# A change to a kernel

A Trainium2 kernel in raw Bass. Each change is traced through the code before it is run; then its result is given, and at the end why.

## The inputs

From the reference program:

~~~python
D_MODEL = 1024
BATCH = 1
SEQ = 1024
DEPTH = 2
DEC_BATCH = 1
DEC_SEQ = 32
PAST_LEN = 512
CHUNK = 64
QBLK = 128
PLE_DIM = 256
ROPE_THETA = 500000.0
EPS = 1e-6
NEG_INF = -1e30
A_HEADS = 8
A_DH = 64
A_WIDTH = A_HEADS * 2 * A_DH
A_ROT = A_DH // 4
B_HEADS = 16
B_DH = 64
B_WIDTH = B_HEADS * B_DH
N_A = (DEPTH + 1) // 2
N_B = DEPTH // 2
kernel_name = 'hybrid_diffattn_stickbreak_stream_step'
_drawn_inputs = setup_inputs
def setup_inputs(seed: int = 0) -> dict:
    key = jax.random.key(seed)
    ks = jax.random.split(key, 24)
    f32 = jnp.float32
    def nrm(k, shape, scale=1.0):
        return jax.random.normal(k, shape, f32) * scale
    return {
        'x_prompt': nrm(ks[0], (BATCH, SEQ, D_MODEL)),
        'x_sample': nrm(ks[1], (DEC_BATCH, DEC_SEQ, D_MODEL)),
        'cache_a_k': nrm(ks[2], (N_A, DEC_BATCH, PAST_LEN, A_HEADS, 2, A_DH)),
        'cache_a_v': nrm(ks[3], (N_A, DEC_BATCH, PAST_LEN, A_HEADS, 2 * A_DH)),
        'cache_b_k': nrm(ks[4], (N_B, DEC_BATCH, PAST_LEN, B_HEADS, B_DH)),
        'cache_b_v': nrm(ks[5], (N_B, DEC_BATCH, PAST_LEN, B_HEADS, B_DH)),
        'p_prompt': nrm(ks[6], (DEPTH, BATCH, SEQ, PLE_DIM)),
        'p_sample': nrm(ks[7], (DEPTH, DEC_BATCH, DEC_SEQ, PLE_DIM)),
        'a_norm_g': 1.0 + nrm(ks[8], (N_A, D_MODEL), 0.02),
        'a_w_in': nrm(ks[9], (N_A, D_MODEL, 4 * A_WIDTH), D_MODEL ** -0.5),
        'a_lam_q1': nrm(ks[10], (N_A, A_DH), 0.1),
        'a_lam_k1': nrm(ks[11], (N_A, A_DH), 0.1),
        'a_lam_q2': nrm(ks[12], (N_A, A_DH), 0.1),
        'a_lam_k2': nrm(ks[13], (N_A, A_DH), 0.1),
        'a_subln_g': 1.0 + nrm(ks[14], (N_A, 2 * A_DH), 0.02),
        'a_w_out': nrm(ks[15], (N_A, A_WIDTH, D_MODEL), A_WIDTH ** -0.5),
        'b_norm_g': 1.0 + nrm(ks[16], (N_B, D_MODEL), 0.02),
        'b_w_in': nrm(ks[17], (N_B, D_MODEL, 4 * B_WIDTH), D_MODEL ** -0.5),
        'b_w_out': nrm(ks[18], (N_B, B_WIDTH, D_MODEL), B_WIDTH ** -0.5),
        'ple_w_proj': nrm(ks[19], (DEPTH, PLE_DIM, D_MODEL), PLE_DIM ** -0.5),
        'ple_w_gate': nrm(ks[20], (DEPTH, D_MODEL, D_MODEL), D_MODEL ** -0.5),
        'final_norm_g': 1.0 + nrm(ks[21], (D_MODEL,), 0.02),
    }
def setup_inputs(seed=0):
    import zlib
    import numpy as np
    out = dict(_drawn_inputs(seed))
    spreads = {}
    factors = {'a_norm_g': 2.985,
     'a_lam_q1': 8.0,
     'a_subln_g': 7.198,
     'b_norm_g': 8.066,
     'final_norm_g': 7.545,
     'cache_a_v': 2.882,
     'cache_b_k': 2.742,
     'a_lam_q2': 3.006}
    for name, (base, spread) in spreads.items():
        noise = np.random.default_rng([zlib.crc32(name.encode()), seed]).standard_normal(out[name].shape)
        drawn = base * np.exp(spread * noise) if base else spread * noise
        out[name] = __import__('jax').numpy.asarray(drawn.astype(out[name].dtype))
    for name, factor in factors.items():
        out[name] = (out[name] * factor).astype(out[name].dtype)
    return out
~~~

## The kernel

This version passes the check below. Parts that the changes do not touch are left out, as marked.

~~~python
import math
from contextlib import ExitStack
import numpy as np
import concourse.bass as bass
from concourse import mybir
F32 = mybir.dt.float32
F32R = mybir.dt.float32r
ACT = mybir.ActivationFunctionType
ALU = mybir.AluOpType
AX = mybir.AxisListType
P = 128
D = 1024
KT = D // P
SEQ, DEC, PAST = 1024, 32, 512
ROWS = SEQ + DEC
NT = SEQ // P
PADDED = SEQ + P
GROUPS = D // P
DH = 64
STAGES = 4
PB = PAST // P
# ... lines 22 to 25 left out
QC = 512
# ... lines 27 to 29 left out
CHUNKS = [(0, QC), (QC, QC), (SEQ, DEC)]
TILES = [(t, P) for t in range(NT)] + [(NT, DEC)]
OUT_SLOTS = STAGES * QC // D
CREDIT = 1
class Count:
    def __init__(self, per, r):
        self.per, self.r, self.seen = per, r, {}
    def nth(self, x, k):
        return self.r * self.per[x] + k + CREDIT
    def before(self, x):
        return self.nth(x, 0)
    def all(self, x):
        return self.nth(x, self.per[x])
# ... lines 43 to 45 left out
def semaphores(nc, ctx, name, per):
    made = {x: nc.alloc_semaphore(f"{name}_{x}") for x in per}
    sems = list(made.values())
# ... lines 49 to 53 left out
def start_credits(eng, S):
    for sem in S.values():
        eng.sem_inc(sem, CREDIT)
def three(pe, out, a, b, start, stop, **kw):
    pairs = [(a[0], b[0]), (a[1], b[0]), (a[0], b[1])]
    for n, (x, y) in enumerate(pairs):
        last = pe.matmul(out, x, y, start=start and n == 0, stop=stop and n == 2, **kw)
    return last
def out_weights(h, part, k):
    return h[part][:, :, :].rearrange("p k n -> p (k n)")[:, k * D:(k + 1) * D]
def norm_phase(nc, top, name, x_in, gain, ident, h, w_in, stage):
    with ExitStack() as ctx:
        sb = lambda n, s, dt=F32: ctx.enter_context(nc.sbuf_tensor(f"{name}_{n}", s, dt))
# ... lines 67 to 74 left out
        per = {"gain": 16, "x_even": 16, "x_odd": 16, "sum": 2, "log": 2, "rstd": 2, "h": 2,
            "turned": 2, "high": 2, "low": 2, "staged": 16, "fill": 1}
        S = semaphores(nc, ctx, name, per)
# ... lines 78 to 94 left out
        def _(sp):
# ... lines 96 to 105 left out
        def _(act):
# ... lines 107 to 118 left out
            def high(at, t, u, n):
                act.wait_ge(S["turned"], at.nth("turned", u + 1))
                act.activation(h[0][:, :, bass.ds(t * P, n)], ps[:, u, :, 0:n], ACT.Copy).then_inc(S["high"], 1)
            rounds(act, statistics, high)
        @block.vector
        def _(dve):
# ... lines 125 to 127 left out
            def scale(at, t, u, n):
                dve.wait_ge(S["rstd"], at.nth("rstd", u + 1))
                if after_first(t):
                    dve.wait_ge(S["low"], at.nth("low", u - 1))
                dve.scalar_tensor_tensor(out=hn[0:n, u, :], in0=xt[0:n, u, :], scalar=rstd[0:n, u:u + 1],
                                         in1=gb[0:n, :], op0=ALU.mult, op1=ALU.mult).then_inc(S["h"], 1)
            def low(at, t, u, n):
                dve.wait_ge(S["high"], at.nth("high", u + 1))
                cols = bass.ds(t * P, n)
                dve.tensor_tensor(h[1][:, :, cols], ps[:, u, :, 0:n], h[0][:, :, cols].bitcast(F32),
                                  ALU.subtract).then_inc(S["low"], 1)
            dve.wait_ge(S["gain"], 16 + 1)
            rounds(dve, scale, low)
        @block.tensor
        def _(pe):
            def turn(at, t, u, n):
                pe.wait_ge(S["h"], at.nth("h", u + 1))
                if after_first(t):
                    pe.wait_ge(S["low"], at.nth("low", u - 1))
# ... lines 147 to 150 left out
def attention_layer(nc, top, name, h, w_in, k_past, v_past, k_out, v_out, o_dram, w_out, consts, stage, core):
    ident = consts["ident"]
    with ExitStack() as ctx:
        sb = lambda n, s, dt=F32: ctx.enter_context(nc.sbuf_tensor(f"{name}_{n}", s, dt))
        pb = lambda n, s: ctx.enter_context(nc.psum_tensor(f"{name}_{n}", s, F32))
        w = [sb("w_high", [P, KT, QC], F32R), sb("w_low", [P, KT, QC], F32R)]
        tok = sb("tok", [P, NT + 1, 3 * P])
        qk = [sb("qk_high", [P, 2, PADDED], F32R), sb("qk_low", [P, 2, PADDED], F32R)]
        kp = sb("kp", [P, PB, P])
        vp = sb("vp", [P, PB, P])
        kpt = [sb("kpt_high", [P, PAST], F32R), sb("kpt_low", [P, PAST], F32R)]
        gate = sb("gate", [P, ROWS])
        gtmp = sb("gtmp", [P, 2, QC])
        o = sb("o", [P, ROWS])
        pj = pb("pj", [P, 3, 512])
        acc = pb("acc", [P, 512])
        sc = pb("sc", [P, 4, 512])
        table = dict(past=32, w_high=KT, w_low=KT, tok_ready=9, pj_tok=9, turned=10, turned_high=10,
                     turned_low=10, tok_stored=64, g_ready=3, g_raw=3, g_clamped=3, g_exp=3, g_log=3,
# ... lines 170 to 173 left out
        table.update(out_high=0, out_low=0, **{f"out_loaded{k}": 0 for k in range(KT)})
        table.update(core.TABLE)
        S = semaphores(nc, ctx, name, table)
        rows_ready = core.ROWS
        B = dict(tok=tok, qk=qk, kpt=kpt, vp=vp, gate=gate, gtmp=gtmp, o=o, pj=pj, acc=acc, sc=sc,
# ... lines 179 to 187 left out
        def out_raw(k):
            slot = k % OUT_SLOTS
            return stage[:, :, :].rearrange("p s n -> p (s n)")[:, slot * D:(slot + 1) * D]
# ... lines 191 to 198 left out
        def _(sp):
# ... lines 200 to 203 left out
            def body(r, more):
# ... lines 205 to 216 left out
                else:
                    for k in range(KT):
                        if k == 0:
                            sp.wait_ge(S["w_low"], at.all("w_low"))
# ... lines 221 to 225 left out
                for c, (c0, cn) in enumerate(CHUNKS):
                    sp.wait_ge(S["o_ready"], at.next("o_ready"))
                    sp.dma_start(o_dram[bass.ds(r, 1), :, c0:c0 + cn].rearrange("o p n -> p (o n)"),
                                 o[:, c0:c0 + cn]).then_inc(S[f"o_stored{c}"], 16)
            def send_rows(r, at):
                sp.wait_ge(S[rows_ready], at.nth(rows_ready, 9))
                for n, out in ((1, k_out), (2, v_out)):
                    cols = slice(n * P, (n + 1) * P)
                    sp.dma_start(out[0:SEQ, bass.ds(r * P, P)].rearrange("(t p) f -> p t f", p=P),
                                 tok[:, 0:NT, cols]).then_inc(S["tok_stored"], 16)
                    sp.dma_start(out[SEQ:ROWS, bass.ds(r * P, P)],
# ... lines 237 to 241 left out
        def turned_bank(n):
            return (acc[:, :], sc[:, 3, :], sc[:, 1, :])[n % TURN_BANKS]
# ... lines 244 to 246 left out
        def _(act):
# ... lines 248 to 251 left out
            def body(r, more):
# ... lines 253 to 255 left out
                def turned_high(n):
                    act.wait_ge(S["turned"], at.next("turned"))
                    if n <= NT:
                        t, m = TILES[n]
                        out, src = qk[0][:, :, t * P:t * P + m], pair_of(n)[:, :, 0:m]
                    else:
                        out, src = kpt[0][:, :], turned_bank(n)
                    act.activation(out, src, ACT.Copy).then_inc(S["turned_high"], 1)
                def gate_raw(c):
                    c0, cn = CHUNKS[c]
                    act.wait_ge(S["g_ready"], at.next("g_ready"))
                    act.wait_ge(S["o_ready"], at.before("o_ready"))
                    act.activation(gate[:, c0:c0 + cn], pj[:, 2, 0:cn], ACT.Copy).then_inc(S["g_raw"], 1)
# ... lines 269 to 278 left out
                for t, n in TILES:
                    act.wait_ge(S["pj_tok"], at.next("pj_tok"))
                    act.activation(tok[0:n, t, 0:P], pj[0:n, t % 2, 0:P], ACT.Copy, scale=DH ** -0.5)
                    act.activation(tok[0:n, t, P:], pj[0:n, t % 2, P:3 * P], ACT.Copy).then_inc(S["tok_ready"], 1)
# ... lines 283 to 288 left out
                def next_weights(k):
                    if more:
                        if k == 0:
                            act.wait_ge(S["g_ready"], at.all("g_ready"))
                        split_w_high(act, r + 1, k)
                    else:
                        if k == 0:
                            act.wait_ge(S["g_ready"], at.all("g_ready"))
# ... lines 297 to 301 left out
        def _(dve):
# ... lines 303 to 305 left out
            dve.memset(qk[0][:, :, ROWS:].bitcast(F32), 0.0)
            dve.memset(qk[1][:, :, ROWS:].bitcast(F32), 0.0)
# ... lines 308 to 313 left out
            def body(r, more):
                at = Count(table, r)
                def turned_low(n):
                    dve.wait_ge(S["turned_high"], at.next("turned_high"))
                    if n <= NT:
                        t, m = TILES[n]
                        cols = slice(t * P, t * P + m)
                        out, sub, src = qk[1][:, :, cols], qk[0][:, :, cols], pair_of(n)[:, :, 0:m]
                    else:
                        out, sub, src = kpt[1][:, :], kpt[0][:, :], turned_bank(n)
                    dve.tensor_tensor(out, src, sub.bitcast(F32), ALU.subtract).then_inc(S["turned_low"], 1)
                def gate_clamp(c):
                    c0, cn = CHUNKS[c]
# ... lines 327 to 329 left out
                    dve.tensor_scalar(gtmp[:, c % 2, 0:cn], gate[:, c0:c0 + cn], -SOFT_MAX, None,
                                      ALU.max).then_inc(S["g_clamped"], 1)
                def gate_soft(c):
                    c0, cn = CHUNKS[c]
                    g = gtmp[:, c % 2, 0:cn]
                    dve.wait_ge(S["g_log"], at.next("g_log"))
                    dve.scalar_tensor_tensor(out=g, in0=gate[:, c0:c0 + cn], scalar=-1.0, in1=g, op0=ALU.mult,
                                             op1=ALU.max).then_inc(S["g_soft"], 1)
                for k in range(NT + 2):
                    turned_low(k)
# ... lines 340 to 349 left out
        def _(pool):
            pool.wait_ge(S["fill"], 1 + 1)
            def body(r, more):
                at = Count(table, r)
                def gate_product(c):
                    c0, cn = CHUNKS[c]
                    g = gate[:, c0:c0 + cn]
# ... lines 357 to 361 left out
        def _(pe):
            pe.wait_ge(S["fill"], 1 + 1)
            def body(r, more):
                at = Count(table, r)
                pe.wait_ge(S["w_low"], at.all("w_low"))
                pe.wait_ge(S[core.PJ_LEFT], at.before(core.PJ_LEFT))
                def project(t, n):
                    pe.wait_ge(S["tok_ready"], at.nth("tok_ready", t - 1))
                    rows = slice(t * P, t * P + n)
                    for k in range(KT):
                        last = three(pe, pj[0:n, t % 2, 0:3 * P], [x[:, k, rows] for x in h],
                                     [x[:, k, 0:3 * P] for x in w], k == 0, k == KT - 1)
                    last.then_inc(S["pj_tok"], 1)
                def turn(n):
                    if n == 0:
                        pe.wait_ge(S["o_ready"], at.before("o_ready"))
                    if n >= TURN_BANKS:
                        pe.wait_ge(S["turned_low"], at.nth("turned_low", n - TURN_BANKS + 1))
                    bank = turned_bank(n)
                    if n <= NT:
# ... lines 382 to 385 left out
                        for a in range(2):
                            last = pe.transpose(bank[:, a * P:a * P + m], tok[0:m, t, a * P:(a + 1) * P],
                                                ident[0:m, 0:m])
                    else:
                        pe.wait_ge(S["past"], at.nth("past", 32))
                        for b in range(PB):
                            last = pe.transpose(bank[:, b * P:(b + 1) * P], kp[:, b, :], ident[:, :])
# ... lines 393 to 397 left out
                def gate_project(c):
                    c0, cn = CHUNKS[c]
                    if c == 0:
                        pe.wait_ge(S[core.G_LEFT], at.before(core.G_LEFT))
                    else:
                        pe.wait_ge(S["g_raw"], at.nth("g_raw", c))
                    for k in range(KT):
                        last = three(pe, pj[:, 2, 0:cn], [x[:, k, 3 * P:] for x in w],
                                     [x[:, k, c0:c0 + cn] for x in h], k == 0, k == KT - 1)
                    last.then_inc(S["g_ready"], 1)
                turn(NT - 1)
                gate_project(0)
                turn(NT)
                turn(NT + 1)
                pe.wait_ge(S["tok_ready"], at.all("tok_ready"))
                core.tensor(pe, at, S, B, gate_project)
            groups(pe, body)
class DifferentialAttention:
    UNITS = [(qb * P, P, (qb + 1) * P) for qb in range(NT)] + [(SEQ, DEC, PAST + DEC)]
    CHUNK_END = {3: 0, 7: 1, 8: 2}
    GATE_AT = (0, 3, 4)
    ROWS, PJ_LEFT, G_LEFT = "rope", "moved", "rstd"
    TABLE = dict(rope=9, pool_link=9, scores=18, neg_max=18, probs=18, weights=9, w_turned=14, moved=14,
# ... lines 421 to 423 left out
    def memory(self, sb):
        return dict(p=([sb(f"p{u}0", [P, SEQ]) for u in range(3)], [sb(f"p{u}1", [P, SEQ]) for u in range(2)]),
                    wt=sb("wt", [P, NT, QC]), wt_sample=sb("wt_sample", [P, PB + 1, DEC]), mean=sb("mean", [P, P]), eps=sb("eps", [P, 1]),
# ... lines 427 to 431 left out
    def groups_of(self, u):
        if u == NT:
            return [(0, PB, P), (PB, 1, DEC)]
        return [(k, min(4, u + 1 - k), P) for k in range(0, u + 1, 4)]
    def scores_of(self, u, c, B):
        q0, n, nk = self.UNITS[u]
        first = self.bank_of(u) * 512
        return B["sc"][0:n, 2 * c:2 * c + 2, :].rearrange("p a n -> p (a n)")[:, first:first + nk]
# ... lines 440 to 443 left out
    def sums_bank(c, B):
        return B["sc"][:, 0, :] if c == 2 else B["acc"][:, :]
    @staticmethod
    def var_bank(c, B):
        return B["sc"][:, 1, :] if c == 2 else B["pj"][:, 2, :]
    def gpsimd(self, pool, at, S, B, gate_product):
        tok, ra = B["tok"], B["ra"]
        for t, n in TILES:
            pool.wait_ge(S["tok_ready"], at.next("tok_ready"))
            pool.wait_ge(S["rope"], at.nth("rope", t))
            x = tok[0:n, t, 0:2 * P].rearrange("p (c d) -> p c d", d=DH)
# ... lines 455 to 462 left out
    def tensor(self, pe, at, S, B, gate_project):
        sc, pj, acc, wt, p = B["sc"], B["pj"], B["acc"], B["wt"], B["p"]
        ring = [0]
        def score(u, c):
            q0, n, nk = self.UNITS[u]
            if u >= 4:
                pe.wait_ge(S["probs"], at.nth("probs", 2 * (u - 1) + c + 1))
            elif u >= 2:
                pe.wait_ge(S["probs"], at.nth("probs", 2 * (u - 2) + c + 1))
            else:
                pe.wait_ge(S["probs"], at.before("probs"))
                pe.wait_ge(S["turned_low"], at.nth("turned_low", NT + 1 if u else 1))
            if n < P:
                pe.sem_inc(S["pe_tick"], 1)
            f = slice(c * DH, (c + 1) * DH)
            keys = [([x[f, 0:PAST] for x in B["kpt"]], 0, PAST), ([x[f, 1, SEQ:ROWS] for x in B["qk"]], PAST, DEC)
                    ] if u == NT else [([x[f, 1, k:min(k + 512, nk)] for x in B["qk"]], k, min(512, nk - k))
                                       for k in range(0, nk, 512)]
            for rhs, k, kn in keys:
                last = three(pe, sc[0:n, 2 * c + self.bank_of(u) + k // 512, k % 512:k % 512 + kn],
                             [x[f, 0, q0:q0 + n] for x in B["qk"]], rhs, True, True)
            last.then_inc(S["scores"], 1)
        def turn_weights(u):
            q0, n, nk = self.UNITS[u]
            pe.wait_ge(S["weights"], at.nth("weights", u + 1))
            for k0, nb, rows in self.groups_of(u):
# ... lines 489 to 492 left out
                bank = pj[0:rows, ring[0] % 2, 0:nb * n].rearrange("p (b n) -> p b n", n=n)
                for b in range(nb):
                    k = (k0 + b) * P
                    last = pe.transpose(bank[:, b, :], p[0][u % 3][0:n, k:k + rows], B["ident"][0:n, 0:n])
                last.then_inc(S["w_turned"], 1)
                ring[0] += 1
        def values(c):
            c0, cn = CHUNKS[c]
            if c == 0:
                pe.wait_ge(S["turned_low"], at.all("turned_low"))
                pe.wait_ge(S["o_ready"], at.before("o_ready"))
            elif c == 1:
                pe.wait_ge(S["o_ready"], at.nth("o_ready", 1))
            else:
                pe.wait_ge(S["probs"], at.all("probs"))
            pe.wait_ge(S["moved"], at.nth("moved", sum(len(self.groups_of(u)) for u in range({0: 4, 1: 8, 2: 9}[c]))))
            out = self.sums_bank(c, B)
            if c == 2:
                for b in range(PB):
                    pe.matmul(out[:, 0:cn], B["vp"][:, b, :], B["wt_sample"][:, b, :], start=b == 0, stop=False)
                last = pe.matmul(out[:, 0:cn], B["tok"][0:DEC, NT, 2 * P:], B["wt_sample"][0:DEC, PB, :],
                                 start=False, stop=True)
            else:
                blocks = 4 * (c + 1)
                for b in range(blocks):
                    q = max(0, b * P - c0)
                    last = pe.matmul(out[:, q:], B["tok"][:, b, 2 * P:], wt[:, b, q:],
                                     start=b == 0, stop=b == blocks - 1)
            last.then_inc(S["pv"], 1)
        def variance(c):
            cn = CHUNKS[c][1]
            pe.wait_ge(S["squared"], at.next("squared"))
            if c == 0:
                pe.wait_ge(S["g_raw"], at.all("g_raw"))
            elif c == 1:
# ... lines 528 to 530 left out
        for u in range(NT + 1):
            for c in range(2):
                score(u, c)
            if u - 3 in self.CHUNK_END:
                values(self.CHUNK_END[u - 3])
            if u >= 2:
                turn_weights(u - 2)
            if u in self.GATE_AT[1:]:
                gate_project(self.GATE_AT.index(u))
# ... lines 540 to 542 left out
        values(1)
        turn_weights(NT)
        values(2)
        variance(1)
        variance(2)
    def scalar(self, act, at, S, B, next_weights, gate):
        p, sc, wt = B["p"], B["sc"], B["wt"]
        gate_raw, gate_log, gate_sigmoid = gate
        ring = [0]
        def probs(u, c):
            q0, n, nk = self.UNITS[u]
# ... lines 554 to 559 left out
        def move(u):
            q0, n, nk = self.UNITS[u]
            if u == 4:
                act.wait_ge(S["pv"], at.nth("pv", 1))
            off = q0 % QC
            for k0, nb, rows in self.groups_of(u):
                act.wait_ge(S["w_turned"], at.next("w_turned"))
                bank = B["pj"][0:rows, ring[0] % 2, 0:nb * n].rearrange("p (b n) -> p b n", n=n)
                out = B["wt_sample"][0:rows, k0:k0 + nb, :] if u == NT else wt[0:rows, k0:k0 + nb, off:off + n]
                act.activation(out, bank, ACT.Copy).then_inc(S["moved"], 1)
                ring[0] += 1
        def square(c):
            cn = CHUNKS[c][1]
            act.wait_ge(S["pv"], at.next("pv"))
            act.wait_ge(S["g_done"], at.all("g_done"))
            act.activation(B["gtmp"][:, c % 2, 0:cn], self.sums_bank(c, B)[:, 0:cn], ACT.Square).then_inc(S["squared"], 1)
        def norm(c):
            c0, cn = CHUNKS[c]
            act.wait_ge(S["var"], at.next("var"))
            act.wait_ge(S[f"o_stored{c}"], at.before(f"o_stored{c}"))
            r = B["o"][:, c0:c0 + cn]
# ... lines 581 to 583 left out
        for u in range(NT + 1):
# ... lines 585 to 588 left out
                probs(u, c)
            if 2 <= u < NT:
                move(u - 2)
            if u - 2 in self.GATE_AT:
                gate_sigmoid(self.GATE_AT.index(u - 2))
            if u - 1 in self.GATE_AT:
                gate_log(self.GATE_AT.index(u - 1))
            if u in self.GATE_AT[1:]:
                gate_raw(self.GATE_AT.index(u))
            if u in (5, 6):
                next_weights(2 * (u - 5))
                next_weights(2 * (u - 5) + 1)
            if u == NT:
                for k in range(4, KT):
                    next_weights(k)
            if u == 6:
                square(0)
            if u == 7:
                norm(0)
        square(1)
        move(NT)
        square(2)
        norm(1)
        norm(2)
    def vector(self, dve, at, S, B, next_weights, gate):
        sc, p, mx, nm, sums = B["sc"], B["p"], B["mx"], B["nm"], B["sums"]
        def maxima(u, c):
            q0, n, nk = self.UNITS[u]
            dve.wait_ge(S["scores"], at.next("scores"))
            s = self.scores_of(u, c, B)
            if u < NT:
                dve.memset(s[0:CHUNK, nk - CHUNK:nk], NEG).then_inc(S["dve_link"], 1)
                dve.wait_ge(S["dve_link"], at.next("dve_link"))
            dve.reduce_max(mx[0:n, u % 2, c:c + 1], s, AX.X).then_inc(S["dve_link"], 1)
            dve.wait_ge(S["dve_link"], at.next("dve_link"))
            dve.tensor_scalar(nm[0:n, u % 2, c:c + 1], mx[0:n, u % 2, c:c + 1], -1.0, None, ALU.mult).then_inc(S["neg_max"], 1)
        def combine(u):
            q0, n, nk = self.UNITS[u]
            dve.wait_ge(S["probs"], at.next("probs"))
            dve.wait_ge(S["probs"], at.next("probs"))
            s, a, b = sums[0:n, u % 2], p[0][u % 3][0:n, 0:nk], p[1][u % 2][0:n, 0:nk]
            dve.reciprocal(s, s).then_inc(S["dve_link"], 1)
            dve.wait_ge(S["dve_link"], at.next("dve_link"))
            dve.tensor_scalar(s[:, 1:2], s[:, 1:2], self.neg_lam[0:n, 0:1], None, ALU.mult).then_inc(S["dve_link"], 1)
            dve.wait_ge(S["dve_link"], at.next("dve_link"))
            dve.tensor_scalar(b, b, s[:, 1:2], None, ALU.mult).then_inc(S["dve_link"], 1)
            dve.wait_ge(S["dve_link"], at.next("dve_link"))
            dve.scalar_tensor_tensor(out=a, in0=a, scalar=s[:, 0:1], in1=b, op0=ALU.mult, op1=ALU.add).then_inc(S["weights"], 1)
        def finish(c):
            c0, cn = CHUNKS[c]
            out = B["o"][:, c0:c0 + cn]
            dve.wait_ge(S["rstd"], at.next("rstd"))
            dve.wait_ge(S["g_done"], at.nth("g_done", c + 1))
            dve.tensor_tensor(out, self.sums_bank(c, B)[:, 0:cn], out, ALU.mult).then_inc(S["dve_link"], 1)
            dve.wait_ge(S["dve_link"], at.next("dve_link"))
            dve.scalar_tensor_tensor(out=out, in0=out, scalar=self.gain[:, 0:1],
                                            in1=B["gate"][:, c0:c0 + cn], op0=ALU.mult, op1=ALU.mult).then_inc(S["o_ready"], 1)
        gate_clamp, gate_soft = gate
        for u in range(NT + 1):
            if u == NT:
                combine(u - 1)
                finish(0)
            for c in range(2):
                maxima(u, c)
            if 1 <= u < NT:
                combine(u - 1)
            if u - 2 in self.GATE_AT:
                gate_soft(self.GATE_AT.index(u - 2))
            if u - 1 in self.GATE_AT:
                gate_clamp(self.GATE_AT.index(u - 1))
            if u == 6:
                next_weights(0)
                next_weights(1)
        for k in range(2, 6):
            next_weights(k)
        combine(NT)
        next_weights(KT - 2)
        next_weights(KT - 1)
        finish(1)
        finish(2)
# ... lines 669 to 675 stand in the diff
    SN = SB * DEC
    ROWS, PJ_LEFT, G_LEFT = "tok_ready", "pv", "g_raw"
    DIAG = sum(c < 2 and b >= 4 * c for c, b, _ in UNITS)
    TABLE = dict(z=N, clamped=N, exp=N, log=N, soft=N, after=N, a=N, running=24 - 4, r_zero=2, dve_link=DIAG + 5)
    def __init__(self, masks):
        self.masks = masks
    def memory(self, sb):
        return dict(m=[sb(f"m{i}", [P, QC]) for i in range(3)], s=[sb(f"s{i}", [P, QC]) for i in range(4)],
                    a=[sb(f"a{i}", [P, QC]) for i in range(4)], r=sb("r", [P, 2, 2, QC]),
                    rs=sb("rs", [P, 2, PB, DEC]), hide=sb("hide", [P, P], F32R),
                    unit=sb("unit", [P, P], F32R))
    def prepare(self, dve, B):
        dve.tensor_scalar(B["hide"][:, :], self.masks["strict"][:, :], -1.0, -NEG, ALU.add, ALU.mult)
        dve.tensor_copy(B["unit"][:, :], B["ident"][:, :])
    def span(self, s):
        c, b, hd = self.UNITS[s]
        q = max(0, b * P - c * QC)
        return q, QC - q, b >= 4 * c
    def views(self, s, B):
        if self.UNITS[s][0] == 2:
            first = s % self.SLOTS
            assert first + 1 < self.SLOTS
# ... lines 698 to 704 stand in the diff
        return sum(self.UNITS[x][0] < 2 and self.UNITS[x][1] > 0 for x in range(s))
# ... lines 706 to 732 stand in the diff
            slot, _, sp, _ = self.views(s, B)
            add = dict(start=False, stop=True, skip_group_check=True)
            pe.wait_ge(S["soft"], at.nth("soft", s + 1))
            if c == 2:
                for hd in range(2):
                    pe.matmul(slot[:, hd, PB * DEC:], B["unit"][:, :], B["hide"][:, 0:DEC], **add)
                    pe.matmul(slot[:, hd, 0:PB * DEC], ones[:, :], B["rs"][:, hd].rearrange("p b n -> p (b n)"), **add)
                    last = pe.matmul(slot[:, hd, :], tri[:, :], sp[:, hd, :], **add)
            else:
                q, n, masked = self.span(s)
                if masked:
                    pe.matmul(slot[:, 0:P], B["unit"][:, :], B["hide"][:, :], **add)
                if b < 4 * c + 3:
                    pe.wait_ge(S["running"], at.nth("running", self.running_before(s - 1)))
                    pe.matmul(slot, ones[:, :], B["r"][:, c, hd, q:], **add)
                last = pe.matmul(slot, tri[:, :], sp, **add)
            last.then_inc(S["after"], 1)
        def values(s):
            c, b, hd = self.UNITS[s]
            a = B["a"][s % 4]
            pe.wait_ge(S["a"], at.nth("a", s + 1))
            if s in (0, self.last_of(0) + 1, self.last_of(1) + 1):
                if c == 0:
                    pe.wait_ge(S["turned_low"], at.all("turned_low"))
                    pe.wait_ge(S["o_ready"], at.before("o_ready"))
                else:
                    pe.wait_ge(S["o_ready"], at.nth("o_ready", c))
            if c == 2:
                for b in range(self.SB):
                    for hd in range(2):
                        f = slice(hd * DH, (hd + 1) * DH)
                        v = B["vp"][:, b, f] if b < PB else B["tok"][:, NT, 2 * P + hd * DH:2 * P + (hd + 1) * DH]
                        col = hd * self.SN + b * DEC
                        last = pe.matmul(acc[f, 0:DEC], v, a[:, col:col + DEC], start=b == 0,
                                         stop=b == PB, skip_group_check=True)
            else:
                q = self.span(s)[0]
                f = slice(hd * DH, (hd + 1) * DH)
                last = pe.matmul(acc[f, q:], B["tok"][:, b, 2 * P + hd * DH:2 * P + (hd + 1) * DH], a[:, q:],
# ... lines 772 to 786 stand in the diff
            if s < self.N:
                m = self.views(s, B)[1]
                act.wait_ge(S["clamped"], at.next("clamped"))
                act.activation(m, m, ACT.Exp).then_inc(S["exp"], 1)
                act.wait_ge(S["exp"], at.next("exp"))
                act.activation(m, m, ACT.Ln, bias=1.0).then_inc(S["log"], 1)
            if s >= 2:
                j = s - 2
                slot, _, _, a = self.views(j, B)
                act.wait_ge(S["after"], at.next("after"))
                act.activation(a, slot, ACT.Exp).then_inc(S["a"], 1)
            if s - 1 in self.GATE_AT:
                gate_raw(self.GATE_AT.index(s - 1))
            if s - 3 in self.GATE_AT:
                gate_log(self.GATE_AT.index(s - 3))
            if s - 5 in self.GATE_AT:
                gate_sigmoid(self.GATE_AT.index(s - 5))
            if s in self.WEIGHTS_AT:
                next_weights(self.WEIGHTS_AT.index(s))
    def vector(self, dve, at, S, B, next_weights, gate):
        strict, strict_sample = self.masks["strict"], self.masks["strict_sample"]
        gate_clamp, gate_soft = gate
        dve.wait_ge(S["running"], at.before("running"))
        dve.wait_ge(S["after"], at.before("after"))
        for c in range(2):
            dve.memset(B["r"][:, c, :, :], 0.0).then_inc(S["r_zero"], 1)
        def softplus(s):
            c = self.UNITS[s][0]
            masked = c == 2 or self.span(s)[2]
            slot, m, sp, _ = self.views(s, B)
            dve.wait_ge(S["log"], at.next("log"))
            if s >= 4:
                dve.wait_ge(S["after"], at.nth("after", s - 3))
                dve.wait_ge(S["running"], at.nth("running", self.running_before(s - 3)))
            ins = dve.tensor_tensor(sp, slot, m, ALU.max)
            if not masked:
                ins.then_inc(S["soft"], 1)
            elif c < 2:
                ins.then_inc(S["dve_link"], 1)
                dve.wait_ge(S["dve_link"], at.next("dve_link"))
                dve.tensor_tensor(sp[:, 0:P], sp[:, 0:P], strict[:, :], ALU.mult).then_inc(S["soft"], 1)
            else:
                ins.then_inc(S["dve_link"], 1)
                dve.wait_ge(S["dve_link"], at.next("dve_link"))
                new = sp[:, :, PB * DEC:]
                dve.tensor_tensor(new, new, strict_sample[:, :, :], ALU.mult).then_inc(S["dve_link"], 1)
                dve.wait_ge(S["dve_link"], at.next("dve_link"))
                rs = B["rs"]
                dve.tensor_copy(rs[:, :, PB - 1, :], new).then_inc(S["dve_link"], 1)
                dve.wait_ge(S["dve_link"], at.next("dve_link"))
                for b in reversed(range(PB - 1)):
                    ins = dve.tensor_tensor(rs[:, :, b, :], rs[:, :, b + 1, :], sp[:, :, (b + 1) * DEC:(b + 2) * DEC],
                                            ALU.add)
                    if b:
                        ins.then_inc(S["dve_link"], 1)
                        dve.wait_ge(S["dve_link"], at.next("dve_link"))
                    else:
                        ins.then_inc(S["soft"], 1)
        def finish(c):
            c0, cn = CHUNKS[c]
            dve.wait_ge(S["pv"], at.next("pv"))
            dve.wait_ge(S["g_done"], at.nth("g_done", c + 1))
            dve.wait_ge(S[f"o_stored{c}"], at.before(f"o_stored{c}"))
            dve.tensor_tensor(B["o"][:, c0:c0 + cn], B["acc"][:, 0:cn], B["gate"][:, c0:c0 + cn], ALU.mult).then_inc(S["o_ready"], 1)
        for s in range(self.N + 4):
            if s < self.N:
                slot, m, _, _ = self.views(s, B)
                dve.wait_ge(S["z"], at.next("z"))
                if s >= 3:
                    dve.wait_ge(S["soft"], at.nth("soft", s - 2))
                else:
                    dve.wait_ge(S["soft"], at.before("soft"))
                dve.tensor_scalar(m, slot, SOFT_MAX, None, ALU.min).then_inc(S["clamped"], 1)
            if 1 <= s <= self.N:
                softplus(s - 1)
            for c in range(3):
                if s - 3 == self.last_of(c):
                    finish(c)
            if s - 2 in self.GATE_AT:
                gate_clamp(self.GATE_AT.index(s - 2))
            if s - 4 in self.GATE_AT:
                gate_soft(self.GATE_AT.index(s - 4))
            if s - 1 in self.WEIGHTS_AT:
                next_weights(self.WEIGHTS_AT.index(s - 1))
    def gpsimd(self, pool, at, S, B, gate_product):
        pool.wait_ge(S["r_zero"], at.all("r_zero"))
        for s, (c, b, hd) in enumerate(self.UNITS):
            if c < 2 and b > 0:
                q = self.span(s)[0]
                pool.wait_ge(S["soft"], at.nth("soft", s + 1))
                pool.wait_ge(S["after"], at.nth("after", s + 1))
                r = B["r"][:, c, hd, q:]
                pool.tensor_tensor(r, r, B["s"][s % 4][:, q:], ALU.add).then_inc(S["running"], 1)
            if s - 5 in self.GATE_AT:
                gate_product(self.GATE_AT.index(s - 5))
def mix_phase(nc, top, name, x_in, x_out, o_dram, p_in, w_gate, w_proj, ident, h,
              final_gain=None):
    with ExitStack() as ctx:
        sb = lambda n, s, dt=F32: ctx.enter_context(nc.sbuf_tensor(f"{name}_{n}", s, dt))
        pb = lambda n, s: ctx.enter_context(nc.psum_tensor(f"{name}_{n}", s, F32))
# ... lines 887 to 906 left out
        S = semaphores(nc, ctx, name, per)
# ... lines 908 to 916 left out
        def _(sp):
# ... lines 918 to 933 left out
            for k, src in enumerate(blocks):
# ... lines 935 to 947 left out
        def _(act):
# ... lines 949 to 1015 left out
        def _(dve):
# ... lines 1017 to 1075 left out
        def _(pe):
            def product(out, n, parts, weights, blocks, split_first=None):
                for half in range(2):
                    for k in range(blocks):
                        if split_first is not None and half == 0:
                            pe.wait_ge(S["w_low"], split_first + k + 1 + 1)
                        last = three(pe, out[0:n, half, :], [x[:, k, 0:n] for x in parts],
# ... lines 1083 to 1119 left out
def start_phase(nc, top, tables, lams, sub_gain, neg_lam, gain):
    lam_init = 0.8 - 0.6 * math.exp(-0.3 * 0)
    with ExitStack() as ctx:
        sb = lambda n, s: ctx.enter_context(nc.sbuf_tensor(f"lam_{n}", s, F32))
        rows, prod, dots = sb("rows", [P, 4, DH]), sb("prod", [P, 2, DH]), sb("dots", [P, 2])
# ... lines 1125 to 1128 left out
        def _(sp):
            for n, row in enumerate(lams):
                sp.dma_start(rows[:, n, :], row.to_broadcast([P, DH])).then_inc(loaded, 16)
# ... lines 1132 to 1136 left out
        def _(act):
# ... lines 1138 to 1141 left out
        def _(dve):
# ... lines 1143 to 1149 left out
def build(nc, A, out):
    y, ak, av, bk, bv = out
    top = ExitStack()
    with top:
        internal = lambda n, s: nc.dram_tensor(n, s, F32, kind="Internal").ap()
        x_mid = internal("x_mid", (ROWS, D))
        o_dram = internal("o_t", (GROUPS, P, ROWS))
# ... lines 1157 to 1159 left out
        h = [top.enter_context(nc.sbuf_tensor(f"h_{n}", [P, KT, ROWS], F32R)) for n in ("high", "low")]
        with ExitStack() as a:
            sb = lambda n, s: a.enter_context(nc.sbuf_tensor(n, s, F32))
# ... lines 1163 to 1168 left out
            stage = sb("stage_a", [P, STAGES, QC])
# ... lines 1170 to 1174 left out
        with ExitStack() as b:
            stage = b.enter_context(nc.sbuf_tensor("stage_b", [P, STAGES, QC], F32))
# ... lines 1177 to 1181 left out
def constants():
    half, theta = DH // 8, 500000.0
    inv = np.float32(theta) ** (-np.arange(half, dtype=np.float32) * np.float32(2.0) / np.float32(DH // 4))
    pos = np.zeros(PADDED, np.float32)
    pos[:SEQ] = np.arange(SEQ)
    pos[SEQ:ROWS] = PAST + np.arange(DEC)
# ... lines 1188 to 1196 left out
def kernel(**inputs):
# ... lines 1198 to 1217 left out
    out = [nc.dram_tensor(f"out_{n}", (ROWS, D), F32, kind="ExternalOutput").ap() for n in names]
# ... lines 1219 to 1221 left out
    p_, s_ = slice(0, SEQ), slice(SEQ, ROWS)
    shape = {"ak": (8, 2, DH), "av": (8, 2 * DH), "bk": (16, DH), "bv": (16, DH)}
    cut = lambda arr, n, rows: arr[rows].reshape(1, 1, -1, *shape[n])
    return (y[p_].reshape(1, SEQ, D), y[s_].reshape(1, DEC, D),
            cut(ak, "ak", p_), cut(av, "av", p_), cut(bk, "bk", p_), cut(bv, "bv", p_),
            cut(ak, "ak", s_), cut(av, "av", s_), cut(bk, "bk", s_), cut(bv, "bv", s_))
~~~

## The check

Each version is built for the chip and then run in the instruction-level simulator with its race detector on. The run must end, and the outputs must be finite and agree with the reference within bounds. A version can fail by a data race, a semaphore race, a deadlock, NaN or inf, wrong values, a read of memory that it has not written, or a refusal by the build. The simulator fills memory that was never written with NaN and refuses most reads of bytes that still belong to an earlier tile.

## Change 1, to the kernel above

~~~diff
--- before.py
+++ after.py
@@ -669,7 +669,8 @@
 class StickBreaking:
     UNITS = [(c, b, hd) for c in range(2) for b in reversed(range(4 * (c + 1))) for hd in range(2)] + [(2, 0, 0)]
     N = len(UNITS)
-    SLOTS = 4
+    PAIRS = N // 2
+    SLOTS = 6
     GATE_AT = (-2, 1, 5)
     WEIGHTS_AT = range(7, 7 + 2 * KT, 2)
     SB = PB + 1
@@ -698,7 +699,10 @@
             wide = lambda x: x[:, 0:2 * self.SN].rearrange("p (h n) -> p h n", h=2)
             return B["sc"][:, first:first + 2, 0:self.SN], wide(B["m"][s % 3]), wide(B["s"][s % 4]), wide(B["a"][s % 4])
         q, n, _ = self.span(s)
-        return tuple(x[:, q:q + n] for x in (B["sc"][:, s % self.SLOTS, :], B["m"][s % 3], B["s"][s % 4], B["a"][s % 4]))
+        return tuple(x[:, q:q + n] for x in (self.bank(s, B), B["m"][s % 3], B["s"][s % 4], B["a"][s % 4]))
+    def bank(self, s, B):
+        slot = s % self.SLOTS
+        return B["sc"][:, slot, :] if slot < 4 else B["pj"][:, slot - 4, :]
     def last_of(self, c):
         return max(s for s, x in enumerate(self.UNITS) if x[0] == c)
     def running_before(self, s):
@@ -706,27 +710,34 @@
     def tensor(self, pe, at, S, B, gate_project):
         sc, acc, qk = B["sc"], B["acc"], B["qk"]
         tri, ones = self.masks["neg_tri"], self.masks["neg_ones"]
-        def scores(s):
-            c, b, hd = self.UNITS[s]
-            slot = sc[:, s % self.SLOTS, :]
+        def scores(i):
+            s = 2 * i
+            c, b, _ = self.UNITS[s]
+            q = self.span(s)[0]
             if s >= self.SLOTS:
-                pe.wait_ge(S["a"], at.nth("a", s - self.SLOTS + 1 + (c == 2)))
+                pe.wait_ge(S["a"], at.nth("a", s + 2 - self.SLOTS))
             else:
                 pe.wait_ge(S["a"], at.before("a"))
+                pe.wait_ge(S["tok_ready"], at.all("tok_ready"))
                 pe.wait_ge(S["turned_low"], at.nth("turned_low", NT + 1 if s else 4))
-            if c == 2:
-                for b in range(self.SB):
-                    for hd in range(2):
-                        f = slice(hd * DH, (hd + 1) * DH)
-                        keys = [x[f, b * P:(b + 1) * P] for x in B["kpt"]] if b < PB else [x[f, 1, SEQ:] for x in qk]
-                        last = three(pe, self.views(s, B)[0][:, hd, b * DEC:(b + 1) * DEC], keys,
-                                     [x[f, 0, SEQ:ROWS] for x in qk], b == 0, True, skip_group_check=True)
-            else:
-                q, n, _ = self.span(s)
-                f = slice(hd * DH, (hd + 1) * DH)
-                c0 = c * QC
-                last = three(pe, slot[:, q:], [x[f, 1, b * P:(b + 1) * P] for x in qk],
-                             [x[f, 0, c0 + q:c0 + QC] for x in qk], True, True, skip_group_check=True)
+            high, low = qk
+            for n, (x, y) in enumerate(((high, high), (low, high), (high, low))):
+                for hd in range(2):
+                    f = slice(hd * DH, (hd + 1) * DH)
+                    last = pe.matmul(self.bank(s + hd, B)[:, q:], x[f, 1, b * P:(b + 1) * P],
+                                     y[f, 0, c * QC + q:(c + 1) * QC], start=n == 0, stop=n == 2,
+                                     skip_group_check=True)
+                    if n == 2:
+                        last.then_inc(S["z"], 1)
+        def sample_scores():
+            s = self.N - 1
+            pe.wait_ge(S["a"], at.nth("a", s - self.SLOTS + 2))
+            for b in range(self.SB):
+                for hd in range(2):
+                    f = slice(hd * DH, (hd + 1) * DH)
+                    keys = [x[f, b * P:(b + 1) * P] for x in B["kpt"]] if b < PB else [x[f, 1, SEQ:] for x in qk]
+                    last = three(pe, self.views(s, B)[0][:, hd, b * DEC:(b + 1) * DEC], keys,
+                                 [x[f, 0, SEQ:ROWS] for x in qk], b == 0, True, skip_group_check=True)
             last.then_inc(S["z"], 1)
         def after(s):
             c, b, hd = self.UNITS[s]
@@ -772,15 +783,20 @@
                                  start=b == 4 * c + 3, stop=b == 0, skip_group_check=True)
             if s == self.last_of(c):
                 last.then_inc(S["pv"], 1)
-        for s in range(self.N + 3):
-            if s < self.N:
-                scores(s)
-            if 2 <= s < self.N + 2:
-                after(s - 2)
-            if s >= 3:
-                values(s - 3)
-            if s in self.GATE_AT:
-                gate_project(self.GATE_AT.index(s))
+        for i in range(self.PAIRS + 3):
+            if i < self.PAIRS:
+                scores(i)
+            elif i == self.PAIRS:
+                sample_scores()
+            for s in range(2 * i - 2, 2 * i):
+                if 0 <= s < self.N:
+                    after(s)
+            for s in range(2 * i - 4, 2 * i - 2):
+                if 0 <= s < self.N:
+                    values(s)
+            for s in range(2 * i, 2 * i + 2):
+                if s in self.GATE_AT:
+                    gate_project(self.GATE_AT.index(s))
     def scalar(self, act, at, S, B, next_weights, gate):
         gate_raw, gate_log, gate_sigmoid = gate
         for s in range(self.N + 2):
~~~

### Trace

1. The hunks in order.
 - Constants: `PAIRS = N // 2`, and `SLOTS` goes from 4 to 6.
 - `views` takes its slot from the new `bank(s, B)`: slots 0..3 are `sc` banks, slots 4 and 5 are `pj[:, 0]` and `pj[:, 1]`.
 - `scores(i)` handles two units (both heads of one block) in two banks, interleaving heads. It waits on `a`, `tok_ready` and `turned_low`, and increments `z` twice. `sample_scores` is split off.
 - The PE loop steps by pairs; `after` and `values` run two units per trip.

2. Sizes. `UNITS` has 8 units for c=0, 16 for c=1 and one sample unit, so N=25 and PAIRS=12. Pairs are units (0,1) to (22,23). The sample unit is 24, with 24 % 6 = 0, so the assert `first + 1 < self.SLOTS` holds and the view is `sc` banks 0 and 1. `TABLE` has `z=N`: 24 increments from pairs plus one from the sample make 25. No SBUF or PSUM tensor is added.

3. Slot reuse: does the `a` wait cover both banks? For s>=6 it is `at.nth("a", s + 2 - self.SLOTS)`. At s=6 the count is 2, units 0 and 1, the former users of slots 0 and 1. At s=12 it is 8, units 0..7, covering 6 and 7. At s=22 it is 18, covering 16 and 17. The sample waits for 24-6+2=20, units 0..19, covering 18 and 19 in slots 0 and 1. Each `a` increment follows the ACT read of the slot, and that follows `after`, which follows the DVE reads through `soft`. Reuse is covered.

4. The new `pj` banks. Slots 4 and 5 were last read by ACT in the `tok` copies; `pe.wait_ge(S["tok_ready"], at.all("tok_ready"))` precedes the first score. The next group's `project` writes them after `core.PJ_LEFT` = "pv" of the whole previous group, whose last increment is in `values(24)` after `a` of 25. The gate keeps `pj[:, 2]`. Covered.

5. The three products. `three` ran (a0,b0), (a1,b0), (a0,b1); the new loop runs (high,high), (low,high), (high,low) with keys first. That is the same set. `start=n == 0` clears written bits of one bank per head, and the two heads sit in separate banks, so neither clears the other. The Trainium skill's PSUM page makes the cleared region the whole 2 KiB bank, so separate banks matter here. The heads also use different row tiles, again into different banks. `after` then adds with `start=False` onto set bits.

6. Is there a cycle? In trip i PE issues scores for 2i and 2i+1, then `after` 2i-2 and 2i-1, then `values` 2i-4 and 2i-3. `scores(6)` needs `a` of units 0..7; `after(7)` was issued in trip 4, and ACT reaches `a(7)` at step 9, which needs `z` of unit 9 from trip 4. `after(11)` in trip 6 needs `soft` 12, done at DVE step 12, which needs `z` of unit 12, issued at the head of trip 6. In trip 12, `after(23)` needs DVE step 24 and so `z(24)`, which `sample_scores` issued just before. In trip 13, `after(24)` needs `softplus(24)` at DVE step 25, which reads no new `z`. `values(8)` in trip 6 needs `o_ready` 1 from `finish(0)` at DVE step 10; its `pv` came in trip 5. `values(24)` in trip 14 needs `finish(1)` at step 26, after `values(23)` in trip 13. Trips 0..14 exist. No cycle.

7. The `a` buffers: `a(j)` overwrites `a[(j-4) % 4]` after `after(j)`. For j=2i-1, `values` up to 2i-5 were issued in earlier trips, exactly j-4. The TensorE page says matmuls complete in program order, so `after(j)` done means `values(j-4)` done. Covered. Gates: `gate_project(1)` in trip 0 waits `g_raw` 1; `gate_project(2)` in trip 2 waits `g_raw` 2, which ACT gives at step 2 after `a(0)`, whose `after(0)` is issued by PE in trip 1. Covered.

8. First trip, banks. `scores(0)` has s=0 and writes `bank(0)` = `sc[:, 0, :]` and `bank(1)` = `sc[:, 1, :]`. Its wait is `at.nth("turned_low", NT + 1 if s else 4)`, so 4. Before the change, unit 0 waited for 4 and wrote bank 0 only; unit 1, with bank 1, waited for NT + 1 = 9. Who else uses `sc[:, 1, :]`? `turned_bank` returns `(acc[:, :], sc[:, 3, :], sc[:, 1, :])[n % TURN_BANKS]`. The value of `TURN_BANKS` is on an omitted line; the three-entry tuple and the 9 asked of later units fit 3. Then turn 8 is in `sc` bank 1, turn 7 in `sc` bank 3, turn 9 in `acc`.

9. Does another line order unit 1 behind turn 8's readers? PE runs `turn(NT)` (8), `turn(NT + 1)` (9), the `tok_ready` wait, then `scores(0)`. `turn(9)` waits `turned_low` at 9-3+1 = 7, turns 0..6. `tok_ready` counts ACT token copies that feed the turns, not reads of the turned results. `past` is a load, and `a` at `before` concerns the previous group. Turn 8's readers are ACT in `turned_high` and DVE in `turned_low`; the wait that needs them, `turned_low` 9, now first comes in `scores(1)`. Nothing printed orders them.

10. Do the bytes overlap? Unit 1 is block b=3, so q=384 and the write covers columns 384..511. Turn 8 has m=32 and its readers take columns 0..31 and 128..159. The bytes are disjoint, so values stay right. The bank is shared, however: PE writes `sc` bank 1 on all 128 partitions while ACT or DVE may read it. The Trainium skill's PSUM page says a TensorE write with a ScalarE or VectorE access to the same bank and quadrant collides even at disjoint columns, and must be guarded by bank. The gap on PE is only turn 9's four transposes, while ACT and then DVE must each finish turn 8, so an overlap is plausible.

11. Slot reuse, the `pj` banks, the pair loop and the counts all hold. The remaining fault is the lost `turned_low` 9 for unit 1: an unordered PSUM bank access in the first stick-breaking group. It produces no wrong numbers by bytes, so the forecast is a bank conflict reported as a data race; the reservation is whether the checker reports disjoint columns.

Verdict before the run: it fails with a data race (chance of passing: 14 in 100).

### Result

The version failed with a data race.

~~~text
PsumBankConflict: PSUM bank conflict (core 0): Activation READ(lb_sc) and the earlier PE WRITE(lb_sc) both use PSUM bank 5, partitions 0-31, and nothing orders them: the earlier instruction is PE instruction #5114 and engine Activation is only synchronized with PE instructions through #5104.
Prior Instruction I-6748 :  PE Matmult out=[dt.float32@lb_sc_set+896:[[2048, 128], [1, 128]]] in=[dt.float32r@lb_qk_low_set+147840:[[2304, 64], [1, 128]], dt.float32r@lb_qk_high_set+148992:[[2304, 64], [1, 128]]] start_tensor_calc=False stop_tensor_calc=True tile_size=(64, 128) tile_position=(64, 0)  update:S[lb_z]++1
Current Instruction I-4854 : ACT Activation wait:S[lb_turned]>=R[Activation_tmp_4851] out=[dt.float32r@lb_qk_high_set+1024:[[2304, 128], [1152, 2], [1, 32]]] in=[dt.float32@lb_sc_set+512:[[2048, 128], [128, 2], [1, 32]], 0, 1, 0] func=ActivationFunctionType.Copy  update:S[lb_turned_high]++1
~~~

## Trying a fix

Steps 8 to 10 found it: I-6748 is unit 1's score write, `sc` bank 1, column 896 - 512 = 384; I-4854 is ACT's `turned_high(8)` read at offset 512. `scores(0)` must wait for `turned_low` NT + 1 = 9, since it fills both banks.

~~~diff
--- before.py
+++ after.py
@@ -720,5 +720,5 @@
                 pe.wait_ge(S["a"], at.before("a"))
                 pe.wait_ge(S["tok_ready"], at.all("tok_ready"))
-                pe.wait_ge(S["turned_low"], at.nth("turned_low", NT + 1 if s else 4))
+                pe.wait_ge(S["turned_low"], at.nth("turned_low", NT + 1))
             high, low = qk
             for n, (x, y) in enumerate(((high, high), (low, high), (high, low))):
~~~

Count 9 follows DVE's read of turn 8, which follows ACT's read, so both leave `sc` bank 1 before unit 1 writes. PE has already issued turns 8 and 9, and DVE runs its `turned_low` calls without needing a score, so a deadlock is unlikely. No count or space changes. The `pj` banks and later slot reuse look ordered; what remains is a fault elsewhere in the pair loop that this early message hid. Chance of passing: 88 in 100.

The patched version passed the check.

The run confirms that count 9 orders turn 8's readers before unit 1's write; the patched version was not run on a chip. The patch cures the fault but gives up the early start of unit 0, which needed only 4. A wait for 9 before head 1's first matmul, untested, would keep it only for head 0's first matmul, since the other two products of unit 0 come after that wait in PE order. That ACT reaches turn 8 without needing a score rests on left-out lines; the passing run supports it.

## Why change 1 failed

PSUM has to be guarded by bank and quadrant, not by column: by the Trainium skill's PSUM page a TensorE write and a ScalarE read in one bank and quadrant collide even at disjoint columns. Before the change unit 1 was its own `scores(1)`, and s=1 chose `NT + 1`. On a chip the colliding read mostly returns wrong data.

The trace in hindsight. The trace's forecast was right, and steps 8 to 10 decided it.

Step 10 says "The bytes are disjoint, so values stay right". By the PSUM page a colliding read mostly returns wrong data, disjoint columns included; step 11's "no wrong numbers by bytes" repeats this.

Step 10 also says the gap is "only turn 9's four transposes". Head 0's first matmul, into bank 0, also precedes the first write to bank 1, and `turn(NT + 1)` waits for `turned_low` 7.

Step 8 inferred `TURN_BANKS` as 3 from the three-entry tuple and the 9, since its own line is left out; the ACT read at `+512`, output `+1024` = 8 × 128, confirms turn 8 in `sc` bank 1. Step 11's doubt about disjoint columns is settled: the checker reports them. Step 11 places the fault in "the first stick-breaking group", which is too narrow: `body` runs the turns and `scores(0)` with the same waits in every group, and the count of 4 leaves turn 8's readers unordered in each.

To carry over. When two loop steps are merged into one that writes both their PSUM banks, check, bank by bank, that the first write to each bank still comes after the wait which that bank needs, even where the columns are disjoint.
